# A change to a kernel

A Trainium2 kernel in Tile. Each change is traced through the code before it is run; then its result is given, and at the end why.

## The inputs

From the reference program:

~~~python
D_MODEL = 1024
BATCH = 1
SEQ = 512
DEPTH = 1
D_POOL = D_MODEL // 4
POOL_WINDOWS = (2, 4, 8, 16)
N_POOL_GROUPS = len(POOL_WINDOWS)
POOL_GROUP = D_POOL // N_POOL_GROUPS
V_HEAD = 128
QK_NOPE = 128
QK_ROPE = 64
N_HEADS = (D_MODEL - D_POOL) // V_HEAD
D_ATT = N_HEADS * V_HEAD
Q_LORA = 384
KV_LORA = 256
D_IN = D_POOL + Q_LORA + KV_LORA + QK_ROPE
ROPE_THETA = 10000.0
Q_BLOCK = 128
PEER_HEADS = 8
PEER_NKEYS = 128
PEER_EXPERTS = PEER_NKEYS * PEER_NKEYS
PEER_DQ = 256
PEER_HALF = PEER_DQ // 2
PEER_TOPK = 16
TOK_CHUNK = 128
ALPHA = (2.0 * DEPTH) ** 0.25
BETA = (8.0 * DEPTH) ** -0.25
LN_EPS = 1e-5
RMS_EPS = 1e-6
kernel_name = 'hybrid_pool_mla_peer_deepnorm_adaln'
~~~

The reference program's inputs, by name, type and shape:

~~~text
x: float32 [1, 512, 1024]
c: float32 [1, 1024]
positions: int32 [1, 512]
w_ada: float32 [1, 1024, 6144]
b_ada: float32 [1, 6144]
w_in: float32 [1, 1024, 960]
pool_w: float32 [1, 4, 64, 64]
pool_scale: float32 [1, 256]
q_norm_g: float32 [1, 384]
w_uq: float32 [1, 384, 1152]
kv_norm_g: float32 [1, 256]
w_ukv: float32 [1, 256, 1536]
w_out: float32 [1, 1024, 1024]
ln1_g: float32 [1, 1024]
ln1_b: float32 [1, 1024]
w_peer_q: float32 [1, 1024, 2048]
peer_keys: float32 [1, 8, 2, 128, 128]
peer_u: float32 [1, 16384, 1024]
peer_v: float32 [1, 16384, 1024]
ln2_g: float32 [1, 1024]
ln2_b: float32 [1, 1024]
~~~

## The kernel

This version passes the check below. Parts that the changes do not touch are left out, as marked.

~~~python
import math
from contextlib import ExitStack
import numpy as np
import concourse.bass as bass
import concourse.tile as tile
from concourse import mybir
from concourse._compat import with_exitstack
F32 = mybir.dt.float32
F32R = mybir.dt.float32r
BF = mybir.dt.bfloat16
I32 = mybir.dt.int32
U32 = mybir.dt.uint32
AF = mybir.ActivationFunctionType
ALU = mybir.AluOpType
AX = mybir.AxisListType
PSUM = bass.MemoryType.PSUM
DRAM = bass.MemoryType.DRAM
P = 128
D = 1024
S = 512
NT = S // P
KD = D // P
D_POOL = 256
Q_LORA = 384
KV_LORA = 256
NH = 6
NOPE = 128
ROPE = 64
PH = 8
NK = 128
NZ = 7
NTR = 2
TOPK = 16
ALPHA = 2.0 ** 0.25
LN_EPS = 1e-5
RMS_EPS = 1e-6
NEG = -1e30
C_ID, C_ONE, C_MASK, C_IOTA, C_INVC, C_COL = 0, 128, 256, 384, 512, 544
C_SEL = 560
C_N = 816
DT = 3
ND = DT * 128
TB = 16
R_TS = 0.12
R_G = (0.31, 0.31, 0.1)
N_RES = 4
N_BACK = 36
RAMP = 12
LAST = 6
LL = 3
N_F = 17
N_S2 = 33
SCF = 15
NPRE = 2
NTP = 0.42
GP = 2
NPRE2 = 8
def shape_consts():
    c = np.zeros((P, C_N), np.float32)
    p = np.arange(P)
    c[:, C_ID:C_ID + P] = np.eye(P)
    c[:, C_ONE:C_ONE + P] = 1.0
    c[:, C_MASK:C_MASK + P] = np.where(p[None, :] > p[:, None], NEG, 0.0)
    c[:, C_IOTA:C_IOTA + P] = p[None, :]
    for n in range(2):
        c[n::32, C_SEL + n * P:C_SEL + n * P + P] = 1.0
    win = np.array([[2, 4], [8, 16]])[:, (p >= 64).astype(int)].T
    t = np.arange(16)
    c[:, C_INVC:C_INVC + 32] = (1.0 / np.minimum(t + 1, win[:, :, None])).reshape(P, 32)
    inv_freq = 10000.0 ** (-np.arange(0, ROPE, 2) / ROPE)
    c[:, C_COL + 0] = inv_freq[p % 32]
    c[:, C_COL + 1] = np.where(p % 64 < 32, -1.0, 1.0)
    c[:, C_COL + 2:C_COL + 4] = 1.0 / win
    c[:, C_COL + 4] = RMS_EPS
    c[:, C_COL + 5] = LN_EPS
    return c
def two_pi_pieces(n=5, bits=8):
    from fractions import Fraction
    r = Fraction(math.pi) * 2 + Fraction(2 * 1.2246467991473532e-16)
    out = []
    for _ in range(n):
        e = math.floor(math.log2(r))
        u = Fraction(2) ** (e - bits + 1)
        q = (r // u) * u
        out.append(float(q))
        r -= q
    return out
def layout(x, c, positions, w_ada, b_ada, w_in, pool_w, pool_scale, q_norm_g, w_uq,
           kv_norm_g, w_ukv, w_out, ln1_g, ln1_b, w_peer_q, peer_keys, peer_u, peer_v,
           ln2_g, ln2_b):
    A = {}
    con = np.ascontiguousarray
    x = np.asarray(x)[0]
    A["xT"] = con(x.T.reshape(KD, P, S).transpose(1, 0, 2))
    A["xr"] = con(x)
    col = lambda v: con(np.asarray(v).reshape(-1, P).T)
    A["cc"] = col(c)
    A["pos"] = con(np.asarray(positions).reshape(1, S))
    w = np.asarray(w_ada)[0]
    A["wada"] = con(w[:, 2 * D:])
    A["wada1"] = con(w[:, :2 * D].reshape(KD, P, 2, KD, P).transpose(3, 1, 0, 2, 4))
    A["bcol"] = col(b_ada)
    A["brow"] = con(np.asarray(b_ada).reshape(1, -1))
    w = np.asarray(w_in)[0]
    o1, o2, o3 = D_POOL, D_POOL + Q_LORA, D_POOL + Q_LORA + KV_LORA
    kr = w[:, o3:]
    A["win"] = con(np.concatenate([w[:, o2:o3], w[:, o1:o2], w[:, :P], kr, kr[:, 32:], kr[:, :32]], 1).reshape(KD, P, NZ * P))
    A["winp"] = con(w[:, P:2 * P].reshape(KD, P, P).transpose(1, 0, 2))
    pw = np.asarray(pool_w)[0]
    bd = np.zeros((2, P, P), pw.dtype)
    for g in range(4):
        o = 64 * (g % 2)
        bd[g // 2, o:o + 64, o:o + 64] = pw[g]
    A["poolw"] = con(bd.transpose(1, 0, 2))
    w = np.asarray(w_uq)[0].reshape(Q_LORA, NH, NOPE + ROPE)
    r = w[:, :, NOPE:]
    rs = np.concatenate([r[:, :, 32:], r[:, :, :32]], 2)
    w = np.concatenate([w[:, :, :NOPE].reshape(Q_LORA, -1), r.reshape(Q_LORA, -1), rs.reshape(Q_LORA, -1)], 1)
    A["wuq"] = con(w.reshape(3, P, 12, P).transpose(1, 2, 0, 3))
    w = np.asarray(w_ukv)[0].reshape(KV_LORA, NH, 2 * P)
    A["wuk"] = con(w[:, :, :P].reshape(2, P, NH, P).transpose(1, 2, 0, 3))
    A["wuv"] = con(w[:, :, P:].reshape(2, P, 2, 384).transpose(2, 1, 0, 3))
    A["wout"] = con(np.asarray(w_out)[0].reshape(KD, P, D))
    A["gcols"] = con(np.concatenate([col(pool_scale), col(q_norm_g), col(kv_norm_g), col(ln1_g), col(ln1_b)], 1))
    A["lnr"] = con(np.concatenate([np.asarray(v).reshape(1, D) for v in (ln1_g, ln1_b, ln2_g, ln2_b)], 0))
    A["wpq"] = con(np.asarray(w_peer_q)[0].reshape(KD, P, 16, P).transpose(2, 1, 0, 3))
    A["keysT"] = con(np.asarray(peer_keys)[0].reshape(16, NK, P).transpose(2, 0, 1))
    A["u"] = con(np.asarray(peer_u)[0])
    A["ut"] = con(A["u"].reshape(NK, NK, KD, P).transpose(0, 3, 2, 1))
    A["v"] = con(np.asarray(peer_v)[0])
    A["cst"] = shape_consts()
    return A
@with_exitstack
def trace(ctx: ExitStack, tc: tile.TileContext, A, out):
    nc = tc.nc
    ctx.enter_context(tc.manual_schedule())
    act, dve, pe, pool, sync = nc.scalar, nc.vector, nc.tensor, nc.gpsimd, nc.sync
    cpool = ctx.enter_context(tc.tile_pool(name="cpool", bufs=1))
    psA = ctx.enter_context(tc.tile_pool(name="psA", bufs=2, space=PSUM))
    dram = ctx.enter_context(tc.tile_pool(name="dram", bufs=1, space=DRAM))
    stages = ctx.enter_context(ExitStack())
    def stage(name, space=None):
        kw = {"space": space} if space else {}
        st = stages.enter_context(ExitStack())
        return st, st.enter_context(tc.tile_pool(name=name, bufs=1, **kw))
    pools = {}
    ps_front, psum = stage("ps_front", PSUM)
    sb_front, pools["S2"] = stage("sb_front")
    pools["sa"] = pools["S2"]
    BUFS = {"S2": N_S2, "F": N_F, "H": 4, "G": 2, "s": 8, "sm": 16, "sr": 1, "sa": 4}
    uid = [0]
    def T(tag, shape, dt=F32):
        uid[0] += 1
        return pools.get(tag, cpool).tile(list(shape), dt, name=f"{tag}_{uid[0]}", tag=tag, bufs=BUFS[tag])
    def row(dt=F32, n=S):
        return T("S2", [P, n], dt)
    def wide(dt=F32, shape=(P, D)):
        return T("F", shape, dt)
    def bank(tag="mm", bufs=3, shape=(P, S)):
        uid[0] += 1
        return psum.tile(list(shape), F32, name=f"ps_{uid[0]}", tag=tag, bufs=bufs)
    def a_bank():
        uid[0] += 1
        return psA.tile([P, S], F32, name=f"a_{uid[0]}", tag="A", bufs=2)
    def f(t):
        return t.bitcast(F32)
    def mm3(o, pairs, first=True, last=True):
        n = len(pairs)
        for i, (lh, ll, rh, rl) in enumerate(pairs):
            pe.matmul(o, lh, rh, start=first and i == 0, stop=False)
            pe.matmul(o, lh, rl, start=False, stop=False)
            pe.matmul(o, ll, rh, start=False, stop=last and i == n - 1)
    def low(lo, src, hi, eng=None):
        if eng is pool:
            pool.tensor_sub(lo, src, f(hi))
        else:
            dve.tensor_sub(lo, src, f(hi))
    def split(hi, lo, src, eng=None):
        act.activation(hi, src, AF.Copy)
        low(lo, src, hi, eng)
    jobs, live, ueng, lows = [], {}, [pool], []
    done = {"load": 0, "split": 0}
    def job(src, shape=(P, KD, P), eng=None, dst=None):
        jobs.append((src, shape, eng, dst))
        return len(jobs) - 1
    def load_to(i):
        while done["load"] < min(i, len(jobs)):
            n = done["load"]
            src, shape, _, _ = jobs[n]
            live[n] = wide(shape=shape)
            sync.dma_start(live[n], src)
            done["load"] += 1
    def split_to(i):
        while done["split"] < min(i, len(jobs)):
            n = done["split"]
            load_to(n + 1)
            _, shape, eng, dst = jobs[n]
            w = live.pop(n)
            if dst is None:
                hi, lo = live[n] = wide(F32R, shape), wide(F32R, shape)
                if eng == "u" and ueng[0] is dve:
                    act.activation(hi, w, AF.Copy)
                    lows.append((lo, w, hi))
                else:
                    split(hi, lo, w, ueng[n % len(ueng)] if eng == "u" else eng)
            else:
                dst(w)
            done["split"] += 1
    def low_now():
        while lows:
            low(*lows.pop(0))
    def weights(i, ahead=3):
        low_now()
        split_to(i + 1)
        load_to(i + 1 + ahead)
        split_to(i + 2)
        return live.pop(i)
    after, soon = [], []
    def flush():
        while after:
            after.pop(0)()
        while soon:
            after.append(soon.pop(0))
    cst = cpool.tile([P, C_N], F32, name="cst")
    ident = cst[:, C_ID:C_ID + P]
    ones = cst[:, C_ONE:C_ONE + P]
    iota = cst[:, C_IOTA:C_IOTA + P]
    ccol = lambda i: cst[:, C_COL + i:C_COL + i + 1]
    gc = cpool.tile([P, 23], F32, name="gc")
    ps_col, qg_col, kvg_col, l1g_col, l1b_col = gc[:, 0:2], gc[:, 2:5], gc[:, 5:7], gc[:, 7:15], gc[:, 15:23]
    cact = cpool.tile([P, 8], F32, name="cact")
    identb = cpool.tile([P, P], BF, name="identb")
    maskb = cpool.tile([P, P], BF, name="maskb")
    modc = cpool.tile([P, 4, 8], F32, name="modc")
    bcol = cpool.tile([P, 6 * KD], F32, name="bcol")
    sync.dma_start(cact, A["cc"])
    act.activation(cact, cact, AF.Silu)
    one = cpool.tile([P, 1], F32, name="one")
    pool.memset(one, 1.0)
    pool.dma_start(bcol, A["bcol"])
    pool.dma_start(gc, A["gcols"])
    posi = row(I32)
    pool.dma_start(posi, A["pos"].to_broadcast([P, S]))
    jz = [job(A["win"][k], (P, NZ * P)) for k in range(KD)]
    jzp = job(A["winp"])
    juk = [job(A["wuk"][:, 3 * m:3 * m + 3], (P, 3, 2, P)) for m in range(2)]
    juv = [job(A["wuv"][m], (P, 2, 384)) for m in range(2)]
    juq = {m: job(A["wuq"][:, 2 * m:2 * m + 2], (P, 2, 3, P)) for m in (3, 4, 5, 0, 1, 2)}
    cz = cpool.tile([P, 2, KD, 32], F32, name="cz")
# ... lines 250 to 253 left out
    def mod_pe(c0, nm=None, dst=None, col=None):
# ... lines 255 to 270 left out
        e = wide()[:, :S]
        act.activation(e, acc, AF.Copy)
        yield
        yield
        if col:
# ... lines 276 to 281 left out
            yield
            return
        dst = dst or wide()
        for n in range(2):
# ... lines 286 to 292 left out
    g2r = cpool.tile([P, D], F32, name="g2r")
    mods = {}
    wo = {}
    WO = (0, 1, 3, 2, 4, 5, 6, 7)
    def wo_dst(c):
        eng = pool if c in (0, 1, 3) else None
        def dst(w):
            if c == 3:
                h, l = wide(F32R), wide(F32R)
                split(h, l, w, eng)
                for n in range(2):
                    wo[c, n] = h[:, n * S:(n + 1) * S], l[:, n * S:(n + 1) * S]
                return
            for n in range(2):
                if c < 5:
# ... lines 308 to 313 left out
                split(*wo[c, n], w[:, n * S:(n + 1) * S], eng)
        return dst
    jwo = []
    for i, c in enumerate(WO):
# ... lines 318 to 325 left out
    MAGIC = 12582912.0
    PI = 3.1415925
# ... lines 328 to 333 left out
    def load_mod(k):
        wa[k] = [wide(shape=(P, 4, 2, P)) for _ in range(2)]
        for b in range(2):
            sync.dma_start(wa[k][b], A["wada1"][k][:, 4 * b:4 * b + 4])
        xT[k] = row()
        sync.dma_start(xT[k], A["xT"][:, k])
        load_to(jz[k] + 1)
# ... lines 341 to 357 left out
    def mod_cols(k):
        acc = sums.pop(k)
        cols[k] = bank("tp", 2)
        for i in range(2):
            for b, a in enumerate(acc):
                pe.matmul(cols[k][:, i:i + 1], a[:, i], one, start=b == 0, stop=b == len(acc) - 1)
    def mod_h(k):
        p = cols.pop(k)
        s, b = modc[:, 0, k:k + 1], modc[:, 1, k:k + 1]
        dve.scalar_tensor_tensor(s, p[:, 1:2], 1.0, bcol[:, KD + k:KD + k + 1], op0=ALU.add, op1=ALU.add)
        dve.tensor_add(b, p[:, 0:1], bcol[:, k:k + 1])
        act.activation(hTh[k], xT[k], AF.Identity, bias=b, scale=s)
        act.activation(xT[k], xT[k], AF.Identity, bias=b, scale=s)
    def win_hi(k):
        load_to(jz[k] + 1)
        done["split"] = jz[k] + 1
        win[k] = wide(F32R, (P, NZ * P)), wide(F32R, (P, NZ * P)), live.pop(jz[k])
        act.activation(win[k][0], win[k][2], AF.Copy)
    def win_low(k):
        h, l, w = win[k]
        low(l, w, h)
        win[k] = h, l
# ... lines 380 to 404 left out
    def col_sc2(x):
        dve.tensor_scalar(modc[:, 2], x, 1.0, None, op0=ALU.add)
    def col_sh2(x):
        dve.tensor_mul(modc[:, 3], l1b_col, modc[:, 2])
        dve.tensor_add(modc[:, 3], modc[:, 3], x)
        dve.tensor_mul(modc[:, 2], modc[:, 2], l1g_col)
    def mods_gen():
        yield from mod_pe(2 * D, "g1")
        yield from mod_pe(4 * D, col=col_sc2)
        yield from mod_pe(3 * D, col=col_sh2)
# ... lines 415 to 451 left out
    def rsqrt(s, v, t):
        dve.reciprocal(s, s)
        dve.tensor_mul(t, s, s)
        dve.tensor_mul(t, t, v)
        dve.tensor_scalar(t, t, -0.5, 1.5, op0=ALU.mult, op1=ALU.add)
        dve.tensor_mul(s, s, t)
# ... lines 458 to 460 left out
    def z_lora(nm, j, n, gcol, p):
# ... lines 462 to 465 left out
        def then():
# ... lines 467 to 478 left out
            def then2():
                m = bank("ms", 1)
                pe.matmul(m, ones, d, start=True, stop=True)
                for i in range(n):
                    dve.scalar_tensor_tensor(z[nm][i], z[nm][i], gcol[:, i:i + 1], m, op0=ALU.mult, op1=ALU.mult)
                    zhl[nm].append((row(F32R), row(F32R)))
                    act.activation(zhl[nm][i][0], z[nm][i], AF.Copy)
                for i in range(n):
                    low(zhl[nm][i][1], z[nm][i], zhl[nm][i][0])
            return then2
        return then
    krT = row()
    def z_kr(r):
        t = row()
        dve.tensor_copy(t[:64], r[64:])
        dve.tensor_mul(t[:64], t[:64], sinT[:64])
        dve.tensor_mul(krT[:64], r[:64], cosT[:64])
        dve.tensor_add(krT[:64], krT[:64], t[:64])
        dve.tensor_copy(krT[64:], krT[:64])
    ch, cl = {}, {}
    def z_pool(j, g):
        wa, wb = row(), row()
        prev = g
        for step in (1, 2, 4, 8)[:2 * j + 2]:
            lo = 64 if step == (2, 8)[j] else 0
            nxt = wa if step in (1, 4) else wb
            if lo:
                act.activation(nxt[:lo], prev[:lo], AF.Copy)
            act.activation(nxt[lo:, :step], prev[lo:, :step], AF.Copy)
            dve.tensor_add(nxt[lo:, step:], prev[lo:, step:], prev[lo:, :S - step])
            prev = nxt
# ... lines 510 to 513 left out
        def then():
            p = bank()
            pe.matmul(p, poolw[:, j * P:(j + 1) * P], m, start=True, stop=True)
            ch[j] = row(F32R)
            cl[j] = row(F32R)
            act.activation(ch[j], p, AF.Copy, scale=ps_col[:, j:j + 1])
            dve.scalar_tensor_tensor(cl[j], p, ps_col[:, j:j + 1], f(ch[j]), op0=ALU.mult, op1=ALU.subtract)
        later.append(then)
# ... lines 522 to 525 left out
    def z_keep(i, p):
        zr[i] = row()
        act.activation(zr[i], p, AF.Copy)
    mg = mods_gen()
    for j in range(2):
# ... lines 531 to 555 left out
    for m in range(2):
        wh, wl = weights(juk[m])
        for h in range(3):
# ... lines 559 to 563 left out
            kT.append(row())
            act.activation(kT[-1], p, AF.Copy)
    act.activation(sinT, sinT, AF.Sin, scale=ccol(1))
    act.activation(cosT, cosT, AF.Sin)
    z_kr(zr[2])
    vR = T("G", [P, NT, NH * P])
    vw = [None]
    def v_part(n, t):
        if t == 0:
            vw[0] = weights(juv[n])
        wh, wl = vw[0]
        p = bank()[:, :384]
        ts = slice(t * P, t * P + P)
        mm3(p, [(kv[k][0][:, ts], kv[k][1][:, ts], wh[:, k], wl[:, k]) for k in range(2)])
        act.activation(vR[:, t, n * 384:(n + 1) * 384], p, AF.Copy)
    for n in range(2):
        for t in range(NT):
# ... lines 581 to 583 left out
    def uq(m):
# ... lines 585 to 589 left out
        if m >= 9:
            t = row()
            dve.tensor_mul(t, p, sinT)
            dve.tensor_add(qT[m - 3], qT[m - 3], t)
            return
        qT[m] = row()
        act.activation(qT[m], p, AF.Copy)
        if m >= 6:
            pool.tensor_mul(qT[m], qT[m], cosT)
    for m in (6, 7, 8, 9, 10, 11, 0, 1):
        uq(m)
        next(mg, None)
        if m in (6, 8):
            z_pool(m // 2 - 3, zr[m // 2 - 3])
    scale = (NOPE + ROPE) ** -0.5
    units = [(h, i) for h in range(0, NH, 2) for i in range(NT)]
    PR = {}
    pTs = T("G", [P, 2, 10, P])
    def att_s(h, i):
# ... lines 609 to 617 left out
        for d, p in enumerate(ps):
            st = T("s", [P, 4])
            dve.reduce_max(st[:, 0:1], p[:, :n], axis=AX.X)
            dve.tensor_scalar(st[:, 1:2], st[:, 0:1], -scale, None, op0=ALU.mult)
            e = row()
            act.activation(e[:, :n], p[:, :n], AF.Exp, bias=st[:, 1:2], scale=scale, accum_out=st[:, 2:3])
            PR[h + d, i] = e, st
    def att_n(h, i):
        e, st = PR[h, i]
        n = (i + 1) * P
        dve.reciprocal(st[:, 3:4], st[:, 2:3])
        dve.tensor_scalar(e[:, :n], e[:, :n], st[:, 3:4], None, op0=ALU.mult)
    def att_t(h, i):
        tp = bank("tp", 2, (P, NT, P))
        e, _ = PR.pop((h, i))
        for k in range(i + 1):
            pe.transpose(tp[:, k], e[:, k * P:(k + 1) * P], ident)
        o = i * (i + 1) // 2
        act.activation(pTs[:, h % 2, o:o + i + 1], tp[:, :i + 1], AF.Copy)
    def att_v(h):
        o = bank("ms", 1)
        for i in range(NT):
            for k in range(i + 1):
                pe.matmul(o[:, i * P:(i + 1) * P], vR[:, k, h * P:(h + 1) * P], pTs[:, h % 2, i * (i + 1) // 2 + k],
                          start=k == 0, stop=k == i)
        ch[2 + h] = row(F32R)
        cl[2 + h] = row(F32R)
        act.activation(ch[2 + h], o, AF.Copy)
        dve.tensor_sub(cl[2 + h], o, f(ch[2 + h]))
    def ln_stats(b, st):
        mv, s, v, t = st[:, 12:14], st[:, 14:15], st[:, 15:16], st[:, 16:17]
        dve.bn_aggr(mv, st[:, 0:12])
        dve.tensor_scalar(v, mv[:, 1:2], LN_EPS, None, op0=ALU.add)
        act.activation(s, v, AF.Sqrt)
        rsqrt(s, v, t)
        return mv[:, 0:1], s
    def layer_norm(x2):
        st = T("s", [P, 24])
        b = st[:, 0:12].rearrange("p (a c) -> p a c", a=2)
        for n in range(2):
            dve.bn_stats(b[:, n], x2[:, n * S:(n + 1) * S])
        m, s = ln_stats(b, st)
        dve.tensor_scalar(x2, x2, m, s, op0=ALU.subtract, op1=ALU.mult)
# ... lines 661 to 676 left out
        layer_norm(x2)
        res.append(x2)
    xn = []
    mixes = {0: mix(0, lambda: None, xn)}
    for u in range(len(units) + 3):
        if u < len(units):
            att_s(*units[u])
        for d in range(2):
            if 1 <= u <= len(units):
                h, i = units[u - 1]
                att_n(h + d, i)
        for d in range(2):
            if u >= 3 and units[u - 3][1] == NT - 1:
                att_v(units[u - 3][0] + d)
            if 2 <= u < len(units) + 2:
                h, i = units[u - 2]
                att_t(h + d, i)
            if u > len(units) + d:
                next(mixes[0])
            next(mg, None)
            flush()
        if u in (1, 2, 5, 6):
            uq(u + 1 - u // 5 * 2)
        elif u in (11, 12):
            later[u - 11]()
        if u in (6, 7, 9, 10):
            split_to(jwo[(6, 7, 9, 10).index(u)] + 1)
    split_to(jwo[7] + 1)
    for _ in mg:
        pass
    hh_t = [T("H", [P, 4, S], F32R) for _ in range(2)]
    hl_t = [T("H", [P, 4, S], F32R) for _ in range(2)]
    h2h = [hh_t[k // 4][:, k % 4] for k in range(KD)]
    h2l = [hl_t[k // 4][:, k % 4] for k in range(KD)]
    x1d = [dram.tile([P, D], F32, name=f"x1d{t}") for t in range(NT)]
    h2r = {}
    def transpose_h2(t, xn):
        ts = slice(t * P, t * P + P)
        full = wide(shape=(P, KD, P))
        for q in range(2):
            tp = bank("tp", 2, (P, 4, P))
            for k in range(4):
                pe.transpose(tp[:, k], xn[:, (4 * q + k) * P:(4 * q + k + 1) * P], ident)
            for k in range(4):
                kk = 4 * q + k
                a, b = modc[:, 2, kk:kk + 1], modc[:, 3, kk:kk + 1]
                act.activation(full[:, kk], tp[:, k], AF.Identity, bias=b, scale=a)
            dve.tensor_copy(hh_t[q][:, :, ts], full[:, 4 * q:4 * q + 4])
            dve.tensor_sub(hl_t[q][:, :, ts], full[:, 4 * q:4 * q + 4], f(hh_t[q][:, :, ts]))
        if t >= DT:
            h2r[t] = wide()
            for q in range(2):
                tp = bank("tp", 2, (P, 4, P))
                for k in range(4):
                    pe.transpose(tp[:, k], full[:, 4 * q + k], ident)
                act.activation(h2r[t][:, q * S:(q + 1) * S], tp.rearrange("p a b -> p (a b)"), AF.Copy)
    back, bf = {}, [None]
    NBF = 6
    nu, used = [0], [0]
    gelus = []
    def u_parts():
        i = nu[0]
        if i >= NK or i - max(used[0], NBF) > N_BACK - 2:
            return
        nu[0] += 1
        while gelus:
            gelus.pop(0)()
        wh, wl = weights(ju[i])
        p = a_bank()[:, :ND]
        for k in range(KD):
            mm3(p, [(wh[:, k], wl[:, k], h2h[k][:, :ND], h2l[k][:, :ND])], first=k == 0, last=k == KD - 1)
            if k == 2:
                low_now()
            yield
        def gelu():
            if i >= NBF:
                back[i] = T("B", [P, ND])
            else:
                if i % 2 == 0:
                    bf[0] = wide()
                back[i] = bf[0][:, i % 2 * ND:(i % 2 + 1) * ND]
            act.activation(back[i], p, AF.Gelu)
        gelus.append(gelu)
    upart = [iter(())]
    def u_part():
        if next(upart[0], 0) == 0:
            upart[0] = u_parts()
            next(upart[0], 0)
    def u_step():
        for _ in upart[0]:
            pass
        n = nu[0]
        for _ in u_parts():
            pass
        return nu[0] > n
    prev = None
    lnr = [wide() for _ in range(2)]
    for j in range(2):
        sync.dma_start(lnr[j], A["lnr"][j:j + 1].to_broadcast([P, D]))
    ueng[0] = None
    for t in range(NT):
        if t >= 2:
            load_to(ju[t - 1])
        if t == 3:
            split_to(ju[1] + 1)
        last = prev
        for _ in mixes.pop(t, None) or mix(t, lambda: transpose_h2(*last), xn):
            pass
        prev = (t, xn.pop())
        if t >= 2:
            pool.dma_start(x1d[t], prev[1])
        else:
            x1 = wide()
            pool.tensor_mul(x1, prev[1], lnr[0])
            pool.tensor_add(x1, x1, lnr[1])
            pool.dma_start(x1d[t], x1)
    del lnr, x1
    for _ in range(2):
        u_step()
    split_to(ju[2] + 1)
    ueng[0] = pool
    split_to(jpq[0] + 1)
    transpose_h2(*prev)
    for _ in range(2, NU0):
        u_step()
    sc, vis, cands = [], [], {}
    v16, i16, sv16, pos16 = [], [], [], []
    for t in range(NT):
        if t % 2 == 0:
            vi = wide(shape=(P, 2, 2, PH, 2, TOPK))
            vis.append(vi)
        v16.append(vi[:, 0, t % 2])
        i16.append(vi[:, 1, t % 2].bitcast(U32))
        sv16.append(v16[t][:, :, 0])
        pos16.append(v16[t][:, :, 1].bitcast(U32))
    def top16(sets):
        for vals, idx, src in sets:
            dve.max(vals[:, 0:8], src)
        for vals, idx, src in sets:
            dve.max_index(idx[:, 0:8], vals[:, 0:8], src)
        for vals, idx, src in sets:
            dve.match_replace(src, vals[:, 0:8], src, NEG)
        for vals, idx, src in sets:
            dve.max(vals[:, 8:16], src)
        for vals, idx, src in sets:
            dve.max_index(idx[:, 8:16], vals[:, 8:16], src)
    def peer_scores(m):
        wh, wl = weights(jpq[m])
        key = row()[:, :NK]
        sync.dma_start(key, A["keysT"][:, m])
        p = bank()
        mm3(p, [(wh[:, k], wl[:, k], h2h[k], h2l[k]) for k in range(KD)])
        flush()
        q = row()
        act.activation(q, p, AF.Copy)
        def then():
            p = bank("tp", 2, (P, NT, NK))
            for t in range(NT):
                pe.matmul(p[:, t], q[:, t * P:(t + 1) * P], key, start=True, stop=True)
            sc.append(row() if m < SCF else wide()[:, :S])
            sc[m] = sc[m].rearrange("p (t i) -> p t i", t=NT)
            act.activation(sc[m], p, AF.Copy)
        after.append(then)
    def top_first(m):
        top16([(v16[t][:, m // 2, m % 2], i16[t][:, m // 2, m % 2], sc[m][:, t]) for t in range(NT)])
    def pair_sums(h, eng):
        cands[h] = (row() if h < 7 else wide())[:, :NT * 64].rearrange("p (t c) -> p t c", t=NT)
        for t in range(0, NT, 2):
            for o, a0, na, nb in ((0, 0, 1, 16), (16, 1, 3, 8), (40, 4, 4, 4), (56, 8, 8, 1)):
                v = vis[t // 2][:, 0, :, h]
                dst = cands[h][:, t:t + 2, o:o + na * nb]
                s1, s2 = v[:, :, 0, a0:a0 + na], v[:, :, 1, 0:nb]
                if na > 1 and nb > 1:
                    dst = dst.rearrange("p t (a b) -> p t a b", a=na)
                    s1, s2 = s1.unsqueeze(3), s2.unsqueeze(2)
                eng.tensor_add(dst, s1.to_broadcast(dst.shape), s2.to_broadcast(dst.shape))
    def top_pairs(h):
        cd = cands.pop(h)
        top16([(sv16[t][:, h], pos16[t][:, h], cd[:, t]) for t in range(NT)])
    g2 = mod_pe(5 * D, "g2", dst=g2r)
    for m in range(16):
        peer_scores(m)
        next(g2, None)
        if m:
            top_first(m - 1)
            if m % 2 == 0:
                pair_sums(m // 2 - 1, pool)
            elif m > 1:
                top_pairs(m // 2 - 1)
    u_step()
    flush()
    u_step()
    top_first(15)
    pair_sums(7, dve)
    top_pairs(7)
    sb_front.close()
    ps_front.close()
    sb_main, main = stage("sb_main")
    pools["B"] = main
    sb_top, pools["sm"] = stage("sb_top")
    pools["sm2"] = pools["gp3"] = pools["bt"] = pools["sm"]
    ps_g, psg = stage("ps_g", PSUM)
    BUFS.update(B=N_BACK, W=4, sm2=2, gp3=2, bt=2, Y=1)
    sel = {}
    def top_second(t):
        H = PH
        sv, pos = sv16[t], pos16[t]
        g = T("sm", [P, H, TOPK])
        dve.tensor_sub(g, sv, sv[:, :, 0:1].to_broadcast([P, H, TOPK]))
        yield 0.17
        act.activation(g, g, AF.Exp)
        j, a, b, u = (T("sm", [P, H, TOPK]) for _ in range(4))
        dve.tensor_copy(j, pos)
        yield 0.17
        dve.tensor_scalar(a, j, 0.125, -1.4375, op0=ALU.mult, op1=ALU.add)
        yield 0.17
        dve.tensor_scalar(a, a, MAGIC, -MAGIC, op0=ALU.add, op1=ALU.add)
        yield 0.17
        dve.tensor_scalar(u, j, 0.25, -6.375, op0=ALU.mult, op1=ALU.add)
        yield 0.17
        dve.tensor_scalar(u, u, MAGIC, -MAGIC, op0=ALU.add, op1=ALU.add)
        yield 0.17
        dve.scalar_tensor_tensor(a, a, 0.0, u, op0=ALU.max, op1=ALU.max)
        yield 0.17
        dve.scalar_tensor_tensor(a, j, -48.0, a, op0=ALU.add, op1=ALU.max)
        yield 0.17
        dve.tensor_scalar(u, a, 8.0, 8.0, op0=ALU.mult, op1=ALU.add)
        yield 0.17
        dve.tensor_scalar(b, a, 4.0, 24.0, op0=ALU.mult, op1=ALU.add)
        yield 0.17
        dve.tensor_tensor(u, u, b, op=ALU.min)
        yield 0.17
        dve.scalar_tensor_tensor(u, a, 48.0, u, op0=ALU.add, op1=ALU.min)
        yield 0.17
        dve.tensor_scalar(b, a, 0.0, 8.0, op0=ALU.is_equal, op1=ALU.mult)
        yield 0.17
        dve.tensor_sub(u, u, b)
        yield 0.17
        dve.tensor_sub(b, j, u)
        yield 0.17
        x, ib, bits = T("sm", [P, 2, TOPK, H], BF), T("sm", [P, 2, TOPK, H], BF), T("bt", [P, 4, 2, TOPK * H], BF)
        dve.tensor_copy(ib, i16[t].rearrange("p h s k -> p s k h"))
        yield 0.17
        for s, y in ((0, a), (1, b)):
            dve.tensor_copy(x[:, s].rearrange("p k h -> p h k"), y)
            yield 0.17
        st = T("s", [P, 24])
        dve.reduce_sum(st[:, 0:8], g, axis=AX.X)
        yield 0.17
        dve.reciprocal(st[:, 8:16], st[:, 0:8])
        yield 0.17
        gate = T("sm", [P, TOPK * H])
        dve.tensor_mul(gate.rearrange("p (k h) -> p h k", h=H), g, st[:, 8:16].unsqueeze(2).to_broadcast([P, H, TOPK]))
        yield 0.17
        xf = x.rearrange("p s k h -> p s (k h)")
        for n in range(3):
            e = 8.0 / 2 ** n
            dve.tensor_scalar(bits[:, n], xf, e, None, op0=ALU.is_ge)
            yield 0.17
            dve.scalar_tensor_tensor(bits[:, 3] if n == 2 else xf, bits[:, n], -e, xf, op0=ALU.mult, op1=ALU.add)
            yield 0.17
        d = T("sm", [P, 2, 8, H], BF)
        dve.tensor_sub(d, ib[:, :, 8:], ib[:, :, :8])
        yield 0.17
        v = T("F", [P, 2, 8, TOPK * H], BF)
        for s in range(2):
            vs = v[:, s].rearrange("p e (k h) -> p e k h", h=H)
            each = [P, 8, TOPK, H]
            dve.tensor_mul(vs, bits[:, 0, s].rearrange("p (k h) -> p k h", h=H).unsqueeze(1).to_broadcast(each), d[:, s].unsqueeze(2).to_broadcast(each))
            yield 0.6
            dve.tensor_add(vs, vs, ib[:, s, :8].unsqueeze(2).to_broadcast(each))
            yield 0.6
        for n, e in ((1, 4), (2, 2), (3, 1)):
            lo, hi = v[:, :, :e], v[:, :, e:2 * e]
            dve.tensor_sub(hi, hi, lo)
            yield 0.1 + e / 8
            dve.tensor_mul(hi, hi, bits[:, n].unsqueeze(2).to_broadcast([P, 2, e, TOPK * H]))
            yield 0.1 + e / 8
            if e > 1:
                dve.tensor_add(lo, lo, hi)
                yield 0.1 + e / 8
        res = T("sm", [P, TOPK * H]), T("sm", [P, TOPK * H])
        for s in range(2):
            dve.tensor_add(res[s], v[:, s, 0], v[:, s, 1])
            yield 0.2
        sel[t] = res[0], res[1], gate
    iotab = cpool.tile([P, P], BF, name="iotab")
    dve.tensor_copy(iotab, iota)
    NQ = P // 4
    Gd = dram.tile([P, ND // TB, NK, TB], F32, name="Gd")
    def g_prep(t):
        i1, i2, gate = sel.pop(t)
        iT, gT, gP = T("sm2", [P, NQ // 2, 2, 8, 2], BF), T("sm", [P, P]), T("gp3", [P, NQ // 2, 3, 8, 2], BF)
        eight = lambda x: x.rearrange("p (q j) -> p q j", j=8)
        twice = lambda x: eight(x).unsqueeze(3).to_broadcast([P, NQ // 2, 8, 2])
        for x, y in ((gate, None), (i2, iT[:, :, 0]), (i1, iT[:, :, 1])):
            uid[0] += 1
            p = psg.tile([P, S], F32, name=f"tr_{uid[0]}", tag="tr", bufs=2)[:, :P]
            pe.transpose(p, x, ident)
            if y is None:
                act.activation(gT, p, AF.Copy)
            else:
                act.activation(y, twice(p), AF.Copy)
        for n in range(3):
            dve.tensor_copy(gP[:, :, n], twice(gT))
            if n < 2:
                dve.tensor_sub(eight(gT), eight(gT), gP[:, :, n, :, 0])
        return iT, gP
    def pairs(x, n):
        return x.rearrange("p a j d -> p (a j) d").unsqueeze(2).to_broadcast([P, n, P // 2, 2])
    def g_tiles():
        PB, L = TB // 4, LL
        oo, pp, parts, stg = {}, {}, {0: g_prep(0)}, None
        rows = lambda x: x.rearrange("p a j (i d) -> p (a j) i d", d=2)
        iota16 = iotab.rearrange("p (i d) -> p i d", d=2).unsqueeze(1).to_broadcast([P, 16, P // 2, 2])
        for q in range(DT * NQ + L + 1):
            t, i = divmod(q, NQ)
            if q % 2 == 0 and 2 <= q <= DT * NQ:
                o1, g = oo[q - 2], parts[(q - 2) // NQ][1][:, (q - 2) % NQ // 2]
                one = o1[0][:, 1:2].rearrange("p a j i -> p a (j i)").to_broadcast([P, 2, 8 * P])
                o1.append(wide(BF, (P, 2, 8, P)))
                dve.tensor_mul(rows(o1[1]), one, pairs(g[:, 1:], 16))
            if q % 2 == 0 and t < DT:
                oo[q] = [wide(BF, (P, 2, 8, P))]
                dve.tensor_tensor(rows(oo[q][0]), iota16, pairs(parts[t][0][:, i // 2], 16), op=ALU.is_equal)
            if q % 2 == 0 and 2 <= q <= DT * NQ:
                dve.tensor_mul(rows(o1[0][:, 1:2]), rows(o1[0][:, 1:2]), pairs(g[:, :1], 8))
            if L <= q < DT * NQ + L:
                j0 = (q - L) % 2 * 4
                ones2, rest = oo.pop(q - L) if j0 else oo[q - L]
                if not j0:
                    oo[q - L + 1] = oo.pop(q - L)
                uid[0] += 1
                p = pp[q - L] = psg.tile([P, 4, P], F32, name=f"gp_{uid[0]}", tag="gp", bufs=4)
                for j in range(4):
                    for n, x in enumerate((rest[:, 0], rest[:, 1], ones2[:, 1])):
                        pe.matmul(p[:, j], ones2[:, 0, j0 + j], x[:, j0 + j], start=n == 0, stop=n == 2)
            if q > L:
                r = q - L - 1
                if r % PB == 0:
                    stg = T("G", [P, NK, TB])
                act.activation(stg[:, :, r % PB * 4:r % PB * 4 + 4], pp.pop(r).rearrange("p t i -> p i t"), AF.Copy)
                if r % PB == PB - 1:
                    sync.dma_start(Gd[:, r // PB], stg)
            if t + 1 < DT:
                if i == 0:
                    nxt, spent = top_second(t + 1), 0.0
                while spent < NTP * i:
                    spent += next(nxt, 99.0)
                if i == NQ - 5 - GP:
                    for _ in nxt:
                        pass
                if i == NQ - 1 - GP:
                    parts[t + 1] = g_prep(t + 1)
            yield KD * R_G[min(t, DT - 1)]
    Gt, GG = {}, 8
    cnt, ns = [0.0], [0]
    def beside(gen, rate):
        for w in gen:
            cnt[0] += rate * KD + (w or 0)
            while cnt[0] >= 1.0:
                cnt[0] -= 1.0
                u_part()
    for _ in range(NPRE):
        u_step()
    ueng[:] = [dve]
    first = [top_second(DT), top_second(0)]
    def both():
        for _ in first[0]:
            next(first[1], None)
            yield 0
    beside(both(), R_TS)
    i1, i2, gate3 = sel.pop(DT)
    ci = T("sm", [P, P])
    dve.scalar_tensor_tensor(ci, i1, 128.0, i2, op0=ALU.mult, op1=ALU.add)
    cidx = cpool.tile([P, P], I32, name="cidx")
    dve.tensor_copy(cidx, ci)
    g3 = cpool.tile([P, P], F32, name="g3")
    dve.tensor_copy(g3, gate3)
    aT = cpool.tile([P, P], F32, name="a3")
    AHEAD = 3
    def gather(table, k):
        g = wide()
        pool.indirect_dma_start(out=g, out_offset=None, in_=table, in_offset=bass.IndirectOffsetOnAxis(ap=cidx[:, k:k + 1], axis=0))
        return g
    def late_rows():
        l1 = [wide() for _ in range(2)]
        for j in range(2):
            pool.dma_start(l1[j], A["lnr"][j:j + 1].to_broadcast([P, D]))
            yield
        for t in range(2, NT):
            x = wide()
            pool.dma_start(x, x1d[t])
            for _ in range(4):
                yield
            dve.tensor_mul(x, x, l1[0])
            for _ in range(3):
                yield
            dve.tensor_add(x, x, l1[1])
            yield
            pool.dma_start(x1d[t], x)
            yield
    def sparse():
        q = [gather(A["u"], k) for k in range(AHEAD - 1)]
        for k in range(P):
            if k + AHEAD <= P:
                q.append(gather(A["u"], k + AHEAD - 1))
            g = q.pop(0)
            dve.scalar_tensor_tensor(g, g, 1.0, h2r[DT], op0=ALU.mult, op1=ALU.mult, accum_out=aT[:, k:k + 1])
            yield
        act.activation(aT, aT, AF.Gelu)
        q = [gather(A["v"], k) for k in range(AHEAD - 1)]
        dve.tensor_mul(aT, aT, g3)
        y3 = T("Y", [P, D])
        extra = late_rows()
        for k in range(P):
            if k >= P // 2:
                next(extra, None)
            if k + AHEAD <= P:
                q.append(gather(A["v"], k + AHEAD - 1))
            g = q.pop(0)
            if k == 0:
                dve.tensor_scalar(y3, g, aT[:, 0:1], None, op0=ALU.mult)
            else:
                dve.scalar_tensor_tensor(y3, g, aT[:, k:k + 1], y3, op0=ALU.mult, op1=ALU.add)
            if k == P - 12:
                load_ln2([DT])
            yield
        yield from finish_steps(DT, [y3[:, n * S:(n + 1) * S] for n in range(2)], pool, True)
    side = sparse()
    for _ in first[1]:
        pass
    for _ in range(NPRE2):
        u_part()
    beside(g_tiles(), 0)
    for _ in range(N_RES):
        u_step()
    ps_g.close()
    sb_top.close()
    sb_w, pools["W"] = stage("sb_w")
    pools["Y"] = pools["W"]
    ps_acc, psacc = stage("ps_acc", PSUM)
    accs = [[psacc.tile([P, S], F32, name=f"acc{t}{n}") for n in range(2)] for t in range(DT)]
    V, Vhl, W = {}, {}, {}
    VL = 2
    def v_load(j):
        if j < NK:
            V[j] = wide()
            sync.dma_start(V[j], A["v"][j * P:(j + 1) * P])
    def g_load(g):
        if g * GG < NK:
            Gt[g] = T("G", [P, ND // TB, GG, TB])
            sync.dma_start(Gt[g], Gd[:, :, g * GG:(g + 1) * GG])
    def v_prep(j):
        if j < NK:
            w, v = back.pop(j), V.pop(j)
            w3 = w.rearrange("p (a b) -> p a b", b=TB)
            tag = "W" if j < NK - RAMP else "B"
            W[j] = T(tag, [P, ND], F32R), T(tag, [P, ND], F32R)
            Vhl[j] = wide(F32R), wide(F32R)
            act.activation(Vhl[j][0], v, AF.Copy)
            dve.tensor_mul(w3, w3, Gt[j // GG][:, :, j % GG])
            act.activation(W[j][0], w, AF.Copy)
            low(Vhl[j][1], v, Vhl[j][0])
            low(W[j][1], w, W[j][0])
            used[0] = j + 1
    def v_mm(t, n, js):
        ts, ns = slice(t * P, t * P + P), slice(n * S, n * S + S)
        mm3(accs[t][n], [(W[j][0][:, ts], W[j][1][:, ts], Vhl[j][0][:, ns], Vhl[j][1][:, ns]) for j in js],
            first=js[0] == 0, last=js[-1] == NK - 1)
    ln2, x1s = [], {}
    def load_ln2(ts):
        if not ln2:
            for j in range(2):
                ln2.append(wide())
                sync.dma_start(ln2[j], A["lnr"][2 + j:3 + j].to_broadcast([P, D]))
        x = T("G", [P, len(ts), D]) if len(ts) > 1 else wide(shape=(P, 1, D))
        for i, t in enumerate(ts):
            x1s[t] = x[:, i]
            sync.dma_start(x1s[t], x1d[t])
    def finish(*a, **kw):
        for _ in finish_steps(*a, **kw):
            pass
    def finish_steps(t, acc, queue=sync, aside=False):
        x = x1s.pop(t)
        st = T("s", [P, 24])
        b = st[:, 0:12].rearrange("p (a c) -> p a c", a=2)
        halves = [slice(n * S, n * S + S) for n in range(2)]
        for n, ns in enumerate(halves):
            dve.tensor_mul(acc[n], acc[n], g2r[:, ns])
            dve.scalar_tensor_tensor(x[:, ns], x[:, ns], ALPHA, acc[n], op0=ALU.mult, op1=ALU.add)
            dve.bn_stats(b[:, n], x[:, ns])
            yield
        mv, s, v = st[:, 12:14], st[:, 14:15], st[:, 15:16]
        dve.bn_aggr(mv, st[:, 0:12])
        dve.tensor_scalar(v, mv[:, 1:2], LN_EPS, None, op0=ALU.add)
        yield
        act.activation(s, v, AF.Sqrt)
        rsqrt(s, v, st[:, 16:17])
        m = mv[:, 0:1]
        if aside:
            nm = st[:, 17:18]
            dve.scalar_tensor_tensor(nm, m, -1.0, s, op0=ALU.mult, op1=ALU.mult)
            yield
            act.activation(x, x, AF.Identity, bias=nm, scale=s)
            pool.tensor_mul(x, x, ln2[0])
            pool.tensor_add(x, x, ln2[1])
            queue.dma_start(out[t * P:(t + 1) * P], x)
            return
        for ns in halves:
            dve.scalar_tensor_tensor(x[:, ns], x[:, ns], m, ln2[0][:, ns], op0=ALU.subtract, op1=ALU.mult)
            dve.scalar_tensor_tensor(x[:, ns], x[:, ns], s, ln2[1][:, ns], op0=ALU.mult, op1=ALU.add)
            queue.dma_start(out[t * P:(t + 1) * P, ns], x[:, ns])
    NB = ND // TB - 1
    Gt[0] = T("G", [P, NB + 1, GG, TB])
    sync.dma_start(Gt[0][:, :NB], Gd[:, :NB, :GG])
    sync.dma_start(Gt[0][:, NB], Gd[:, NB, :GG])
    for j in range(VL):
        v_load(j)
    v_prep(0)
    nu0, ns0 = nu[0], ns[0]
    NJ = 2 * NK - nu0 - RAMP - 4
    np_, nl = [1], [VL]
    for j in range(NK):
        while nl[0] < min(NK, np_[0] + VL):
            v_load(nl[0])
            nl[0] += 1
# ... lines 1204 to 1232 left out
def kernel(**inputs):
# ... lines 1234 to 1238 left out
    for name, a in arrays.items():
        aps[name] = nc.dram_tensor(f"in_{name}", a.shape, mybir.dt.from_np(a.dtype), kind="ExternalInput").ap()
    out = nc.dram_tensor("out_0", (S, D), F32, kind="ExternalOutput").ap()
    with tile.TileContext(nc) as tc:
        trace(tc, aps, out)
    r = run_bass_kernel_spmd(nc, [{f"in_{n}": a for n, a in arrays.items()}], core_ids=[0])
    return np.asarray(r.results[0]["out_0"]).reshape(1, S, D)
~~~

## The check

Each version is built for the chip and then run in the instruction-level simulator with its race detector on. The run must end, and the outputs must be finite and agree with the reference within bounds. A version can fail by a data race, a semaphore race, a deadlock, NaN or inf, wrong values, a read of memory that it has not written, or a refusal by the build. The simulator fills memory that was never written with NaN and refuses most reads of bytes that still belong to an earlier tile. Tile gives a tile its slot at its first write; tiles of one tag take their slots in the order in which the code first writes them, while other ready work may be reordered; a deadlock over slots is found when the kernel is built. The race detector takes semaphore waits and drains, with what follows from them, as order. Queue order serves between TensorE's matmuls and transposes, except in the row-tile case below; on another engine it does not order a compute instruction's write after an earlier compute instruction's read, whatever the distance. It also counts as data races, when nothing orders them, two engines on one PSUM bank and 32-partition quadrant, reads included; two matmuls from different row tiles of one tiling mode into one bank and quadrant; and two Pool instructions in which different Q7 cores both read or both write the same 16 partitions, the cores being counted from each operand's start partition. A wait on an engine's compute instruction covers its earlier compute instructions. Most reads of SBUF or PSUM bytes last written under another tensor's name are refused, padding included.

## Change 1, to the kernel above

~~~diff
--- before.py
+++ after.py
@@ -44,6 +44,7 @@
 R_TS = 0.12
 R_G = (0.31, 0.31, 0.1)
 N_RES = 4
+NA = 3
 N_BACK = 36
 RAMP = 12
 LAST = 6
@@ -874,9 +875,9 @@
     sb_main, main = stage("sb_main")
     pools["B"] = main
     sb_top, pools["sm"] = stage("sb_top")
-    pools["sm2"] = pools["gp3"] = pools["bt"] = pools["sm"]
+    pools["gr"] = pools["sm2"] = pools["gp3"] = pools["bt"] = pools["sm"]
     ps_g, psg = stage("ps_g", PSUM)
-    BUFS.update(B=N_BACK, W=4, sm2=2, gp3=2, bt=2, Y=1)
+    BUFS.update(gr=2, B=N_BACK, W=4, sm2=2, gp3=2, bt=2, Y=1)
     sel = {}
     def top_second(t):
         H = PH
@@ -966,7 +967,7 @@
     Gd = dram.tile([P, ND // TB, NK, TB], F32, name="Gd")
     def g_prep(t):
         i1, i2, gate = sel.pop(t)
-        iT, gT, gP = T("sm2", [P, NQ // 2, 2, 8, 2], BF), T("sm", [P, P]), T("gp3", [P, NQ // 2, 3, 8, 2], BF)
+        iT, gT, gP = T("sm2", [P, NQ // 2, 2, 8, 2], BF), T("gr", [P, P]), T("gp3", [P, NQ // 2, 3, 8, 2], BF)
         eight = lambda x: x.rearrange("p (q j) -> p q j", j=8)
         twice = lambda x: eight(x).unsqueeze(3).to_broadcast([P, NQ // 2, 8, 2])
         for x, y in ((gate, None), (i2, iT[:, :, 0]), (i1, iT[:, :, 1])):
@@ -981,7 +982,7 @@
             dve.tensor_copy(gP[:, :, n], twice(gT))
             if n < 2:
                 dve.tensor_sub(eight(gT), eight(gT), gP[:, :, n, :, 0])
-        return iT, gP
+        return iT, gP, gT
     def pairs(x, n):
         return x.rearrange("p a j d -> p (a j) d").unsqueeze(2).to_broadcast([P, n, P // 2, 2])
     def g_tiles():
@@ -995,12 +996,16 @@
                 o1, g = oo[q - 2], parts[(q - 2) // NQ][1][:, (q - 2) % NQ // 2]
                 one = o1[0][:, 1:2].rearrange("p a j i -> p a (j i)").to_broadcast([P, 2, 8 * P])
                 o1.append(wide(BF, (P, 2, 8, P)))
-                dve.tensor_mul(rows(o1[1]), one, pairs(g[:, 1:], 16))
+                dve.tensor_mul(rows(o1[1]), one, pairs(g[:, :2], 16))
             if q % 2 == 0 and t < DT:
                 oo[q] = [wide(BF, (P, 2, 8, P))]
                 dve.tensor_tensor(rows(oo[q][0]), iota16, pairs(parts[t][0][:, i // 2], 16), op=ALU.is_equal)
             if q % 2 == 0 and 2 <= q <= DT * NQ:
-                dve.tensor_mul(rows(o1[0][:, 1:2]), rows(o1[0][:, 1:2]), pairs(g[:, :1], 8))
+                r = rows(o1[0][:, 1:2])[:, :8 - NA]
+                dve.tensor_mul(r, r, pairs(g[:, 2:], 8)[:, :8 - NA])
+                for j in range(8 - NA, 8):
+                    k = (q - 2) % NQ * 4 + j
+                    act.activation(o1[0][:, 1, j], o1[0][:, 1, j], AF.Copy, scale=parts[(q - 2) // NQ][2][:, k:k + 1])
             if L <= q < DT * NQ + L:
                 j0 = (q - L) % 2 * 4
                 ones2, rest = oo.pop(q - L) if j0 else oo[q - L]
~~~

### Trace

1. The hunks, in order.
- `NA = 3` is a new constant.
- `pools["gr"]` joins the `sb_top` pool, and `BUFS` gets `gr=2`: a new SBUF tag with two slots. No other count in `BUFS` moves.
- In `g_prep`, `gT` moves from tag `sm` to tag `gr`, still `[P, P]` fp32.
- `g_prep` returns `gT` as a third element.
- In `g_tiles`, `rest` takes `g[:, :2]` in place of `g[:, 1:]`.
- The in-place multiply of `o1[0][:, 1:2]` now covers rows 0 to 4 on VectorE with `g[:, 2:]`. Rows 5 to 7 become ScalarE copies scaled by a column of `gT`.
- No PSUM bank, DRAM tensor or hand-written semaphore is touched.

2. Do the three pieces still add up to the gate? In `g_prep`, trip n=0 writes `gP[:, :, 0]` = bf16(gate), and `gT` becomes the remainder. Trip n=1 writes piece 1 and subtracts it. Trip n=2 writes piece 2 from `gT`, with no subtraction because of `if n < 2`. So `gT` ends as the fp32 value whose bf16 rounding is piece 2. Before the change, `rest` held pieces 1 and 2, and `ones2[:, 1]` held piece 0. Now `rest` holds pieces 0 and 1, and `ones2[:, 1]` holds piece 2. The matmul loop `enumerate((rest[:, 0], rest[:, 1], ones2[:, 1]))` sums all three in either case. Only the order of the additions differs.

3. Is the ScalarE column the right token? `eight` maps token = 8·block + j. At even q the block is `(q - 2) % NQ // 2`, and `k = (q - 2) % NQ * 4 + j`.
- q=2: block 0, k = 5, 6, 7.
- q=34: the tile index is 32 // 32 = 1, block 0, k = 5 to 7 of `parts[1]`.
- q=96: 94 // 32 = 2, 94 % 32 = 30, block 15, k = 125 to 127.

All lie within 128 and match the block that `g` takes. The row `o1[0][:, 1, j]` is a 0/1 bf16 row of 128. Its copy with that scale gives bf16(residual) where the one stands, which equals piece 2. Rows 5 to 7 therefore agree with what VectorE would have written.

4. Shapes. `g` is `[P, 3, 8, 2]`, so `g[:, :2]` passes through `pairs(..., 16)` as `[P, 16, 64, 2]`, the shape of `rows(o1[1])`. `pairs(g[:, 2:], 8)[:, :5]` is `[P, 5, 64, 2]`, and `r` is the same. The name `r` is reused by `r = q - L - 1`, but that assignment precedes every later use within its branch, so nothing stale is read. The scale is a `[P, 1]` fp32 column in SBUF; the Trainium skill states that an activation takes its scale as an immediate or a per-partition pointer operand. Input and output are bf16 in SBUF, so the PSUM write-dtype rule does not enter.

5. Who orders the new accesses? `one` is a read of `o1[0][:, 1:2]` by the VectorE multiply into `o1[1]`. The ScalarE in-place copies write rows 5 to 7 of the same tile later in the code, so a tracked write-after-read dependency puts a wait between the engines. The VectorE in-place multiply writes rows 0 to 4, disjoint from them. The matmuls of block q−2 read `ones2[:, 1]` from q+1 on (`L` is 3), after both writers in trace order, and Tile records both. `gT` is last written by the n=1 `tensor_sub`, and the ScalarE reads come later in the code. These are ordinary tile dependencies.

6. Can the two `gr` slots deadlock? Three tiles are made: `g_prep(0)` before the loop, `g_prep(1)` at q=29 and `g_prep(2)` at q=61. The third needs slot 0. The last read of the first `gT` is at q=32, earlier in the code. Nothing that read waits for lies behind q=61. Tag `sm` loses one user per tile and keeps sixteen slots, so it only gets looser.

7. Does the new tag fit in SBUF? Two slots of 128 × 4 B are 1024 B per partition, and no count is lowered to pay for them. `sm` stays at 16 × 512. The total while `sb_top` is open can be formed from printed lines, per partition.
- `F`: 17 × 4096 = 69632. `H`: 4 × 8192 = 32768. `G`: 2 × 12288 = 24576, the maximum being `vR` and `Gt`. `s`: 8 × 96 = 768. Sum: 127744.
- `cpool` singles: `cst` 3264, `gc` 96 when padded, `cact` 32, `one` 32, `identb` and `maskb` 512, `modc` 128, `bcol` 192, `cz` 2048, `g2r` 4096, `iotab` 256, `cidx`, `g3` and `a3` 1536. Sum: 12192. Running total: 139936.
- `sb_main`: `B` is 36 × 1536 = 55296. Running total: 195232.
- `sb_top` before the change: `sm` 16 × 512 = 8192, `sm2` 2 × 1024 = 2048, `gp3` 2 × 1536 = 3072, `bt` 2 × 2048 = 4096. Sum: 17408. Total: 212640.

8. What is the limit? The Trainium skill's SBUF page gives 224 KiB active less 16 KiB of descriptor scratch, about 208 KiB, which is 212992 B. The earlier version stands at 212640, leaving 352 B, consistent with its passing. With `gr` the total is 213664, which is 672 B too much. Dropping the small padding assumptions (about 60 B for `gc` and `one`) does not close the gap.

9. Could anything in that sum not be live together? `sb_front` is closed before `sb_main` opens, so `S2` and `sa` are not counted. `Y` is not counted either: with `pools["Y"]` set only at `sb_w`, the 4096 B would already break the passing version if they fell in `cpool`. `F`, `H`, `G` and `s` have no entry in `pools`, so they go to `cpool`, which lives for the whole kernel. `B` is in use during `g_tiles`, since `u_parts` fills `back`, and all `sb_top` tags lie above it. Hidden lines could only add `cpool` tiles, such as a possible user of `sr`, which shrinks the room further.

10. Weighing. The arithmetic, the column index, the shapes, the ordering and the slot rotation all close in favour of the change. The space does not: a new 1024 B tag meets 352 B of room, and no slot count is reduced. That is independent of any schedule and is met while memory is laid out at build time. The forecast is that the build refuses the kernel for lack of SBUF space. The remaining doubt is the exact usable limit, which the skill gives as approximate.

Verdict before the run: the build refuses it (chance of passing: 19 in 100).

### Result

The version was refused by the build.

~~~text
ValueError: Not enough space for pool "sb_top" with 18 kb per partition, max_allocated=0 in MemoryType.SB. There was 17.1875 kb per partition left
  Pool allocated at kernel.py:146
  line 1248, in kernel: trace(tc, aps, out)
~~~

## Trying a fix

Steps 7 and 8 found it: the two `gr` slots lift "sb_top" from 17 kb to the message's 18 kb, against 17.1875 kb left. A repair must free 0.8125 kb; keeping `gT` in `sm`, whose sixteen slots allow its longer life, needs none of it.

~~~diff
--- before.py
+++ after.py
@@ -876,7 +876,7 @@
     pools["B"] = main
     sb_top, pools["sm"] = stage("sb_top")
-    pools["gr"] = pools["sm2"] = pools["gp3"] = pools["bt"] = pools["sm"]
+    pools["sm2"] = pools["gp3"] = pools["bt"] = pools["sm"]
     ps_g, psg = stage("ps_g", PSUM)
-    BUFS.update(gr=2, B=N_BACK, W=4, sm2=2, gp3=2, bt=2, Y=1)
+    BUFS.update(B=N_BACK, W=4, sm2=2, gp3=2, bt=2, Y=1)
     sel = {}
     def top_second(t):
@@ -968,5 +968,5 @@
     def g_prep(t):
         i1, i2, gate = sel.pop(t)
-        iT, gT, gP = T("sm2", [P, NQ // 2, 2, 8, 2], BF), T("gr", [P, P]), T("gp3", [P, NQ // 2, 3, 8, 2], BF)
+        iT, gT, gP = T("sm2", [P, NQ // 2, 2, 8, 2], BF), T("sm", [P, P]), T("gp3", [P, NQ // 2, 3, 8, 2], BF)
         eight = lambda x: x.rearrange("p (q j) -> p q j", j=8)
         twice = lambda x: eight(x).unsqueeze(3).to_broadcast([P, NQ // 2, 8, 2])
~~~

`sb_top` returns to 17 kb, which fits in 17.1875 kb. The new risk is slot life: the first `gT` is read until q=32. Before that read only eleven `sm` tiles of `top_second(1)` and the second `gT` are written, twelve against sixteen slots, and `top_second(2)` starts after it. The next tile repeats this. The ScalarE copies remain, with tracked order; a fault that the space refusal hid is the remaining doubt. Chance of passing: 90 in 100.

The patched version passed the check.

The run confirms that the build accepts `sb_top` without `gr`, and that sixteen `sm` slots hold the longer-lived `gT`; nothing was run on a chip. The patch cures the fault: the pool really is smaller, and no order is added. It gives up only the separate tag. The ScalarE copies and the swapped pieces stay and passed together, so no run tested any of these hunks alone.

## Why change 1 failed

Slots are counted per tag, so a user leaving `sm` frees nothing: it keeps its sixteen from `"sm": 16`, while `gr` adds its own two. The rule comes from the message: a pool must fit in what the pools already open have left in its partition. Before the change, `gT` lived in a slot that `sm` already paid for, and the pool fitted with 192 B to spare.

On a chip. The build refuses this version, so no program exists and nothing reaches a chip.

The trace in hindsight. Steps 7 and 8 decided it: the `sb_top` figure of 17408 B, plus 1024 B for `gr`, matches the message exactly.

Step 8 is false in "leaving 352 B" and in "672 B too much", and step 10 repeats the first in "352 B of room". Step 8's "about 60 B" of padding is also wrong: `gc` is 92 B in 96 and `one` is 4 B in 32, which is 32 B together. The message leaves 17600 B, so the margin was 192 B and the overrun 832 B. The 160 B between the sums is not explained by printed lines.

The doubt over the usable limit is settled far enough for a refusal. The arithmetic, columns, shapes and ordering of steps 2 to 5 are supported by the patched version passing with those lines unchanged. The patched version does not show step 6's rotation of two `gr` slots, since it has no such tag.

To carry over. When a change moves a tile to a new tag while the memory is nearly full, add the new tag's slots times its size to the pool. The old tag keeps its slots unless their count is lowered or no tile uses it any more, and its slot size shrinks only if its largest tile left. Compare the sum in bytes with what is left.
